# A change to a kernel

A Trainium2 kernel in Tile. Each change is traced through the code before it is run; then its result is given, and at the end why.

## The inputs

From the reference program:

~~~python
D_MODEL = 2048
BATCH = 1
SEQ = 512
DEPTH = 1
DEC_BATCH = 8
DEC_SEQ = 16
PAST_LEN = 512
CHUNK = 64
QBLOCK = 128
HEAD_DIM = 128
SB_HEADS = 6
BAND_HEADS = 6
MEM_HEADS = 4
SB_WIDTH = SB_HEADS * HEAD_DIM
BAND_WIDTH = BAND_HEADS * HEAD_DIM
MEM_WIDTH = MEM_HEADS * HEAD_DIM
N_MEM = 256
BAND_LEFT_CHUNKS = 8
BAND_ROWS = BAND_LEFT_CHUNKS * CHUNK
MAX_REL = 256
IN_WIDTH = 4 * SB_WIDTH + 4 * BAND_WIDTH + 2 * MEM_WIDTH + 3 * D_MODEL
RMS_EPS = 1e-6
NEG_INF = -1e30
kernel_name = "sandwich_gated_stickbreak_chunkband_stream_step"
_drawn_inputs = setup_inputs
def setup_inputs(seed: int = 0) -> dict:
    key = jax.random.key(seed)
    ks = jax.random.split(key, 24)
    nrm = lambda k, shape, scale: jax.random.normal(k, shape, jnp.float32) * scale
    band_rows = min(BAND_ROWS, PAST_LEN)
    return {
        'x_prompt': nrm(ks[0], (BATCH, SEQ, D_MODEL), 1.0),
        'x_sample': nrm(ks[1], (DEC_BATCH, DEC_SEQ, D_MODEL), 1.0),
        'cache_sb_k': nrm(ks[2], (DEPTH, DEC_BATCH, PAST_LEN, SB_HEADS, HEAD_DIM), 1.0),
        'cache_sb_v': nrm(ks[3], (DEPTH, DEC_BATCH, PAST_LEN, SB_HEADS, HEAD_DIM), 1.0),
        'cache_band_k': nrm(ks[4], (DEPTH, DEC_BATCH, band_rows, BAND_HEADS, HEAD_DIM), 1.0),
        'cache_band_v': nrm(ks[5], (DEPTH, DEC_BATCH, band_rows, BAND_HEADS, HEAD_DIM), 1.0),
        'cache_mem_k': nrm(ks[6], (DEPTH, DEC_BATCH, N_MEM, MEM_HEADS, HEAD_DIM), 1.0),
        'cache_mem_v': nrm(ks[7], (DEPTH, DEC_BATCH, N_MEM, MEM_HEADS, HEAD_DIM), 1.0),
        'mem_prompt': nrm(ks[8], (BATCH, N_MEM, D_MODEL), 1.0),
        'g_pre': 1.0 + nrm(ks[9], (DEPTH, D_MODEL), 0.02),
        'w_in': nrm(ks[10], (DEPTH, D_MODEL, IN_WIDTH), D_MODEL ** -0.5),
        'rel_bias': nrm(ks[11], (DEPTH, BAND_HEADS, 2 * MAX_REL + 1), 0.1),
        'g_mem': 1.0 + nrm(ks[12], (DEPTH, D_MODEL), 0.02),
        'w_mem_kv': nrm(ks[13], (DEPTH, D_MODEL, 2 * MEM_WIDTH), D_MODEL ** -0.5),
        'w_up_sb': nrm(ks[14], (DEPTH, SB_WIDTH, D_MODEL), SB_WIDTH ** -0.5),
        'w_up_band': nrm(ks[15], (DEPTH, BAND_WIDTH, D_MODEL), BAND_WIDTH ** -0.5),
        'w_up_mem': nrm(ks[16], (DEPTH, MEM_WIDTH, D_MODEL), MEM_WIDTH ** -0.5),
        'w_out': nrm(ks[17], (DEPTH, D_MODEL, D_MODEL), D_MODEL ** -0.5),
        'g_post': 1.0 + nrm(ks[18], (DEPTH, D_MODEL), 0.02),
    }
def setup_inputs(seed=0):
    import zlib
    import numpy as np
    out = dict(_drawn_inputs(seed))
    spreads = {}
    factors = {'rel_bias': 4.855, 'g_mem': 2.902, 'g_post': 4.021}
    for name, (base, spread) in spreads.items():
        noise = np.random.default_rng([zlib.crc32(name.encode()), seed]).standard_normal(out[name].shape)
        drawn = base * np.exp(spread * noise) if base else spread * noise
        out[name] = __import__('jax').numpy.asarray(drawn.astype(out[name].dtype))
    for name, factor in factors.items():
        out[name] = (out[name] * factor).astype(out[name].dtype)
    return out
~~~

## The kernel

This version passes the check below. Parts that the changes do not touch are left out, as marked.

~~~python
from contextlib import ExitStack
import concourse.bass as bass
import concourse.tile as tile
from concourse import mybir
from concourse.masks import make_identity
from concourse._compat import with_exitstack
F32 = mybir.dt.float32
F32R = mybir.dt.float32r
AF = mybir.ActivationFunctionType
ALU = mybir.AluOpType
AX = mybir.AxisListType
PSUM = bass.MemoryType.PSUM
DRAM = bass.MemoryType.DRAM
P = 128
D = 2048
KB = D // P
KH = KB // 2
TP = 512
NB = 8
TS = 16
NT = TP + NB * TS
HF = NT // 2
PAST = 512
NMEM = 256
REL = 256
EXT = 656
# ... lines 27 to 35 stand in the diff
    ctx: ExitStack,
    tc: tile.TileContext,
    x_prompt, x_sample, cache_sb_k, cache_sb_v, cache_band_k, cache_band_v,
    cache_mem_k, cache_mem_v, mem_prompt, g_pre, w_in, rel_bias, g_mem, w_mem_kv,
    w_up_sb, w_up_band, w_up_mem, w_out, g_post,
    y_p, y_s, sbk_p, sbv_p, bdk_p, bdv_p, mk_p, mv_p, sbk_s, sbv_s, bdk_s, bdv_s,
# ... lines 42 to 48 stand in the diff
    pw = ctx.enter_context(tc.tile_pool(name="pw", bufs=2))
    const = ctx.enter_context(tc.tile_pool(name="const", bufs=1))
    xs = ExitStack()
    xpool = xs.enter_context(tc.tile_pool(name="xpool", bufs=1, side="right"))
    dpool = ctx.enter_context(tc.tile_pool(name="dpool", bufs=1, space=DRAM))
    ident = const.tile([P, P], F32, name="ident")
    make_identity(nc, ident)
    msb = const.tile([P, P], F32, name="msb")
    nsb = const.tile([P, P], F32, name="nsb")
    xq = [[tuple(xpool.tile([P, KH, HF], F32R, name=f"x{n}{i}{j}") for n in "hl") for j in range(2)] for i in range(2)]
# ... lines 59 to 64 stand in the diff
            return [(t_, prompt[t * P:(t + 1) * P])]
        rows = [32 * (b % 4) + TS * (b // 4) for b in range(NB)]
        return [(t_[r:r + TS], sample[b * TS:(b + 1) * TS]) for b, r in enumerate(rows)]
    def stream_order(ap):
        return ap.rearrange("p (j a i) -> p a j i", a=2, i=TS)
    def split(hi, lo, src):
        ACT.copy(hi, src)
        DVE.tensor_tensor(lo, src, hi.bitcast(F32), op=ALU.subtract)
    class Slab:
        def __init__(self, tiles, step):
            self.tiles, self.step = tiles, step
        def __getitem__(self, at):
            return self.tiles[at[1] // self.step][:, at[1] % self.step]
    def parts_of(srcs, pool=None, bufs=None):
        hs, ls = [], []
        for src in srcs:
            shape = list(src.shape)
            wh = (pool or pw).tile(shape, F32R, tag="wh", name="wh", bufs=bufs or B["wh"])
            wl = (pool or pw).tile(shape, F32R, tag="wl", name="wl", bufs=bufs or B["wl"])
            split(wh, wl, src)
            hs.append(wh)
            ls.append(wl)
        step = srcs[0].shape[1]
        return Slab(hs, step), Slab(ls, step)
    def load_w(src, shape, pool=None, bufs=None):
        raw = pw.tile(shape, F32, tag="wr", name="wr", bufs=B["wr"])
        SP.dma_start(raw, src)
        step = 512 // shape[2]
        return parts_of([raw[:, k:min(k + step, shape[1])] for k in range(0, shape[1], step)], pool, bufs)
# ... lines 94 to 99 left out
        DVE.tensor_tensor(q, r, r, op=ALU.mult)
        DVE.tensor_tensor(q, q, v, op=ALU.mult)
        DVE.tensor_scalar(q, q, -0.5, 1.5, op0=ALU.mult, op1=ALU.add)
        DVE.tensor_tensor(r, r, q, op=ALU.mult)
        return r
    psx = ExitStack()
    ps_acc = psx.enter_context(tc.tile_pool(name="ps_acc", bufs=2, space=PSUM))
    ps_a = psx.enter_context(tc.tile_pool(name="ps_a", bufs=4, space=PSUM))
    def bank(name):
        return ps_a.tile([P, 512], F32, tag="pa", name=name)
    def mm3(out, ah, al, bh, bl, start, stop):
        PE.matmul(out, ah, bh, start=start, stop=False)
        PE.matmul(out, ah, bl, start=False, stop=False)
        PE.matmul(out, al, bh, start=False, stop=stop)
    def proj(w, col, kn, src, acc, half=8):
        for k0 in range(0, kn, half):
            n = min(half, kn - k0)
            wh, wl = load_w(w[k0 * P:(k0 + n) * P, col:col + P].rearrange("(k p) c -> p k c", p=P), [P, n, P])
            for k in range(n):
                bh, bl = src(k0 + k)
                first, last = k0 + k == 0, k0 + k == kn - 1
                for a, b, f, l in ((wh, bh, True, False), (wh, bl, False, False), (wl, bh, False, True)):
                    for s in range(2):
                        PE.matmul(acc[:, s, :HF], a[:, k], b[s],
                                  start=first and f, stop=last and l)
    def x_src(k):
        h, l = ([xq[k // KH][j][n][:, k % KH] for j in range(2)] for n in range(2))
        return h, l
    def new_acc():
        return ps_acc.tile([P, 2, 512], F32, tag="acc", name="acc")
    def halves(t):
        return t.rearrange("p (s n) -> p s n", s=2)
    with ExitStack() as m0:
        pm = m0.enter_context(tc.tile_pool(name="pm", bufs=1))
# ... lines 134 to 148 left out
        tp = bank("tp")
# ... lines 150 to 154 left out
        for k0 in range(0, KB, 2):
            tp = bank("tp").rearrange("p (k n) -> p k n", k=2)
# ... lines 157 to 166 left out
        POOL.affine_select(mtmp, mtmp, pattern=[[-TS, NB], [-1, TS]], compare_op=ALU.is_gt,
                           fill=0.0, base=0, channel_multiplier=1)
        POOL.affine_select(mtmp, mtmp, pattern=[[TS, NB], [0, TS]], compare_op=ALU.is_ge,
                           fill=0.0, base=TS - 1, channel_multiplier=-1)
# ... lines 171 to 178 left out
        def norm_x(t):
# ... lines 180 to 185 left out
            for kg in range(4):
                tp = bank("tp")
# ... lines 188 to 205 left out
        for cb in range(2):
            acc = new_acc()
            for k0 in range(0, KB, 2):
                wh, wl = load_w(w_kv[k0 * P:(k0 + 2) * P, cb * 512:(cb + 1) * 512]
                                .rearrange("(k p) c -> p k c", p=P), [P, 2, 512])
                for kk in range(2):
                    k = k0 + kk
                    for t in range(2):
                        c = slice(t * P, (t + 1) * P)
                        mm3(acc[:, t], mh[:, k, c], ml[:, k, c], wh[:, kk], wl[:, kk], k == 0, k == KB - 1)
                for f in extra.get(cb * 8 + k0 // 2, ()):
                    f()
            kv = pm.tile([P, 2, 512], F32, tag="kv", name="kv")
            for t in range(2):
# ... lines 220 to 227 stand in the diff
        for t in (qm, wTm):
            POOL.memset(t, 0.0)
        return qm, wTm
    def masked(t, lead):
        ap = t[:, 0, 0, 0:TS] if lead else t[:, 0, 0:TS]
        part = list(ap.ap[0])
        n = (lead or 1) * 4
        return bass.AP(tensor=ap.tensor, offset=ap.offset, ap=[part, [64, n], [48, 2], [1, TS]])
    def ext_ap(h, off, dims):
        t = rext_d[h:h + 1, off:off + 1]
        return bass.AP(tensor=t.tensor, offset=t.offset, ap=dims)
    def interleave(*gens):
        gens = list(gens)
        while gens:
            for g in list(gens):
                try:
# ... lines 244 to 317 stand in the diff
                qb = 2 * pair + ql_
                nk = (qb + 1) * P
                n = max(256, nk)
# ... lines 321 to 329 stand in the diff
                        POOL.affine_select(t[:, nk - P:nk], t[:, nk - P:nk], pattern=[[-1, P]],
                                           compare_op=ALU.is_gt, fill=f, base=0, channel_multiplier=1)
                    stick(b, e, nk)
                else:
                    DVE.scalar_tensor_tensor(b[:, :nk], s[:, :nk], SCALE, strip[:, 0:nk][:, ::-1],
                                             op0=ALU.mult, op1=ALU.add)
                    softmax(b[:, :nk], b[:, :nk])
                yield
                tp = bank("tp")
                for kb in range(qb + 1):
                    PE.transpose(tp[:, kb * P:(kb + 1) * P], b[:, kb * P:(kb + 1) * P], ident)
                cc = slice(ql_ * P, (ql_ + 1) * P)
                split(wth[:, :qb + 1, cc], wtl[:, :qb + 1, cc], tp[:, :nk].rearrange("p (k n) -> p k n", n=P))
                yield
            o = bank("o")
            for kb in range(nkb):
                mm3(o[:, :256], vh[:, kb], vl[:, kb], wth[:, kb], wtl[:, kb], kb == 0, kb == nkb - 1)
            c = slice(pair * 256, pair * 256 + 256)
            DVE.tensor_tensor(sg[:, c], o[:, :256], sg[:, c], op=ALU.mult)
            yield
    def stick(b, e, n):
        DVE.tensor_tensor_scan(e[:, 0:n][:, ::-1], e[:, 0:n][:, ::-1], e[:, 0:n][:, ::-1], 1.0,
                               op0=ALU.mult, op1=ALU.bypass)
        DVE.tensor_tensor(b[:, 0:n - 1], b[:, 0:n - 1], e[:, 1:n], op=ALU.mult)
    def softmax(p, s, scale=1.0):
        t = pa.tile([P, 3], F32, tag="sm", name="sm", bufs=4)
        DVE.tensor_reduce(t[:, 0:1], s, op=ALU.max, axis=AX.X, negate=True)
        if scale != 1.0:
            DVE.tensor_scalar(t[:, 0:1], t[:, 0:1], scale, None, op0=ALU.mult)
        ACT.activation(p, s, AF.Exp, bias=t[:, 0:1], scale=scale, accum_out=t[:, 1:2])
        DVE.reciprocal(t[:, 2:3], t[:, 1:2])
# ... lines 361 to 367 stand in the diff
            mm3(s[:, :NMEM], qh[:, c], ql[:, c], kh, kl, True, True)
            b = pa.tile([P, NMEM], F32, tag="b", name="b", bufs=B["b"])
            softmax(b, s[:, :NMEM], SCALE)
            yield
            tp = bank("tp")
            for kb in range(2):
                PE.transpose(tp[:, kb * P:(kb + 1) * P], b[:, kb * P:(kb + 1) * P], ident)
            split(wth[:, :, c], wtl[:, :, c], tp[:, :NMEM].rearrange("p (k n) -> p k n", n=P))
            yield
        o = bank("o")
# ... lines 378 to 385 stand in the diff
        def load_v(b):
# ... lines 387 to 418 stand in the diff
            POOL.tensor_tensor(b[:, TP:], b[:, TP:], msb, op=ALU.mult)
            DVE.tensor_tensor(e[:, TP:], e[:, TP:], nsb, op=ALU.max)
            stick(b, e, NT)
        elif kind == "bd":
            for src, c, st in ((s, slice(0, TP), strips[0]), (s2[:, :P], slice(TP, NT), strips[1])):
                DVE.scalar_tensor_tensor(b[:, c], src, SCALE, st[:, ::-1], op0=ALU.mult, op1=ALU.add)
            softmax(b, b)
        else:
            softmax(b[:, :nc_], s[:, :nc_], SCALE)
# ... lines 428 to 440 stand in the diff
        yield
        steps = [(par, kb) for par in range(2) for kb in range(nkb)]
        if new:
            steps = ["new"] + steps
        for i, st in enumerate(steps):
            for j in range(4):
                if st == "new":
                    l, r = wn[:, 32 * j:32 * j + 32], vn
                else:
                    par, kb = st
                    l, r = wTm[:, kb, j, par * 32:par * 32 + 32], vcs[4 * par + j][:, kb]
                PE.matmul(o[32 * j:32 * j + 32, :P], l, r, start=i == 0, stop=i == len(steps) - 1,
                          tile_position=(0, 32 * j))
# ... lines 454 to 476 stand in the diff
            st3 = pa.tile([P, P], F32, tag="st3", name="st3")
            for bb in range(NB):
                SP.dma_start(st3[bb * TS:(bb + 1) * TS], ext_ap(h, 112, [[1, TS], [0, NB], [1, TS]]))
            for base, cm, step in ((TS - P, 1, TS), (P - 1, -1, -TS)):
# ... lines 481 to 625 stand in the diff
        r = po.tile([P, NT], F32, tag="or", name="or", bufs=2)
        SP.dma_start(r, osg_d[i])
        hh = po.tile([P, NT], F32R, tag="oh", name="oh")
        ll = po.tile([P, NT], F32R, tag="ol", name="ol")
        split(hh, ll, r)
        return hh, ll
    def o_src(k):
        return [[t[:, j * HF:(j + 1) * HF] for j in range(2)] for t in parts[k]]
    def up(i):
        w_up, nh, i0 = branches[i // KB]
# ... lines 636 to 639 left out
        sig = po.tile([P, NT], F32, tag="sig", name="sig")
        SP.dma_start(sig, sig_d[i])
        acc = new_acc()
        proj(w_up[0], j * P, nh, o_src, acc)
        if i < KB:
            DVE.tensor_tensor(halves(merged[:, j]), acc[:, :, :HF], halves(sig), op=ALU.mult)
        else:
            DVE.tensor_tensor(halves(sig), acc[:, :, :HF], halves(sig), op=ALU.mult)
# ... lines 648 to 658 stand in the diff
    SP.dma_start(gpb, g_post[0:1, :].to_broadcast([P, D]))
    yt = [py.tile([P, D], F32, name=f"yt{t}") for t in range(5)]
    ssq = py.tile([P, 5, 4], F32, name="ssq")
    for cb in range(4):
        cs = slice(cb * 512, (cb + 1) * 512)
        accs = [ps_y.tile([P, 512], F32, tag="ya", name="ya") for _ in range(5)]
        def w_slab(k0, *where):
            return load_w(w_o[k0 * P:(k0 + 2) * P, cs].rearrange("(k p) c -> p k c", p=P), [P, 2, 512], *where)
        def mm(t, k0, wh, wl):
# ... lines 668 to 677 left out
        for k0 in range(0, KB - 2 * late, 2):
            wh, wl = w_slab(k0)
# ... lines 680 to 715 left out
def kernel(**inputs):
# ... lines 717 to 721 left out
    for name in _INS:
        a = np.ascontiguousarray(inputs[name])
        arrays[f"in_{name}_dram"] = a
        args.append(nc.dram_tensor(f"in_{name}_dram", a.shape, mybir.dt.from_np(a.dtype), kind="ExternalInput").ap())
    for i, shape in enumerate(_OUTS):
        args.append(nc.dram_tensor(f"out_{i}_dram", shape, F32, kind="ExternalOutput").ap())
# ... lines 728 to 731 left out
~~~

## The check

Each version is built for the chip and then run in the instruction-level simulator with its race detector on. The run must end, and the outputs must be finite and agree with the reference within bounds. A version can fail by a data race, a semaphore race, a deadlock, NaN or inf, wrong values, a read of memory that it has not written, or a refusal by the build. The simulator fills memory that was never written with NaN and refuses most reads of bytes that still belong to an earlier tile. Tile gives a tile its slot at its first write; tiles of one tag take their slots in the order in which the code first writes them, while other ready work may be reordered; a deadlock over slots is found when the kernel is built.

## Change 1, to the kernel above

~~~diff
--- before.py
+++ after.py
@@ -27,9 +27,10 @@
 EPS = 1e-6
 NEG = -1e30
 SCALE = 128.0 ** -0.5
-B = dict(wr=3, wh=4, wl=4, kc=2, kt=4, vc=8, sg=3, b=1, e=1, raw=1, q=1, k=1, v=1, wt=1)
+B = dict(wr=3, wh=4, wl=4, kc=3, kt=3, vc=6, sg=3, b=2, q=2, v=1, wt=1, nat=1)
 LATE = 4
 FIRST = 4
+LAST = 24
 C_SB, C_BD, C_MM, C_GATE = 0, 3072, 6144, 7168
 @with_exitstack
 def stream_step_kernel(
@@ -42,7 +43,6 @@
 ):
     nc = tc.nc
     PE, ACT, DVE, POOL, SP = nc.tensor, nc.scalar, nc.vector, nc.gpsimd, nc.sync
-    KQ = SP
     x_p = x_prompt[0]
     x_s = x_sample.rearrange("b t d -> (b t) d")
     w_in, w_kv, w_o = w_in[0], w_mem_kv[0], w_out[0]
@@ -59,6 +59,10 @@
     rext_d = dpool.tile([6, EXT], F32, name="rext_d")
     kv_d = dpool.tile([NMEM, 1024], F32, name="kv_d")
     osg_d = [dpool.tile([P, NT], F32, name=f"osg_d{i}") for i in range(16)]
+    b12_d = [dpool.tile([P, KH, HF], F32, name=f"b12_d{i}") for i in range(2)]
+    sg_d = [dpool.tile([P, NT], F32, name=f"sg_d{i}") for i in range(16)]
+    q_d, k_d, v_d = ([tuple(dpool.tile([P, TP], F32, name=f"{n}{c}_d{i}") for c in "hl")
+                      + (dpool.tile([P, P], F32, name=f"{n}s_d{i}"),) for i in range(m)] for n, m in (("q", 16), ("k", 12), ("v", 12)))
     sig_d = [dpool.tile([P, NT], F32, name=f"sig_d{i}") for i in range(3 * KB)]
     def blocks(t_, prompt, sample, t):
         if t < 4:
@@ -220,8 +224,221 @@
                 ACT.activation(kv[:, t], acc[:, t], AF.Copy, scale=mr[t])
             POOL.dma_start((mk_p, mv_p)[cb].rearrange("l b (t p) h e -> p (l b t) (h e)", p=P), kv)
             POOL.dma_start(kv_d[:, cb * 512:(cb + 1) * 512].rearrange("(t p) c -> p t c", p=P), kv)
-    br = ExitStack()
-    stg = br.enter_context(tc.tile_pool(name="stg", bufs=3))
+    def operand(n, pool):
+        return tuple(pool.tile([P, KH, HF], F32R, name=f"t{c}{n}") for c in "hl")
+    def put_sig(i, sig):
+        ACT.dma_start(sig_d[i], sig)
+    gs = ExitStack()
+    stg = xs.enter_context(tc.tile_pool(name="stg", bufs=4))
+    tpool = gs.enter_context(tc.tile_pool(name="tpool", bufs=1, reuse_waits="tile"))
+    b11, b12, b21, b22 = xq[0][0], xq[0][1], xq[1][0], xq[1][1]
+    def gate(i):
+        acc = new_acc()
+        proj(w_in, C_GATE + i * P, KB, x_src, acc)
+        sig = stg.tile([P, NT], F32, tag="o", name="sig")
+        ACT.activation(halves(sig), acc[:, :, :HF], AF.Sigmoid)
+        put_sig(i, sig)
+    for d, t in zip(b12_d, b12):
+        ACT.dma_start(d, t.bitcast(F32))
+    t1, t2, t4 = (operand(n, tpool) for n in (1, 2, 4))
+    t3 = b12
+    sw = gs.enter_context(tc.tile_pool(name="sw", bufs=1, reuse_waits="tile"))
+    def flat():
+        return sw.tile([P, TP], F32, tag="nat", name="nat", bufs=B["nat"])
+    def whole(q, k, t):
+        DVE.tensor_tensor(t, q[0][:, k].bitcast(F32), q[1][:, k].bitcast(F32), op=ALU.add)
+        return t
+    def minus(to, k, a, b):
+        DVE.tensor_tensor(b, a, b, op=ALU.subtract)
+        split(to[0][:, k], to[1][:, k], b)
+    def sums(k):
+        r = stg.tile([P, NT], F32, tag="o", name="r")
+        r0, r1 = r[:, :HF], r[:, HF:]
+        r2 = flat()[:, :HF]
+        whole(b11, k, r0), whole(b12, k, r1), whole(b22, k, r2)
+        minus(t1, k, r1, r0)
+        minus(t2, k, r2, r0)
+        minus(t4, k, whole(b21, k, r1), r0)
+    for i in range(FIRST):
+        gate(i)
+        for k in range(KH * i // FIRST, KH * (i + 1) // FIRST):
+            sums(k)
+    def sums3():
+        for k in range(KH):
+            r = stg.tile([P, NT], F32, tag="o", name="r")
+            minus(t3, k, whole(b22, k, r[:, :HF]), whole(b12, k, r[:, HF:]))
+    psx.close()
+    psb = ExitStack()
+    ps_q = psb.enter_context(tc.tile_pool(name="ps_q", bufs=8, space=PSUM, reuse_waits="tile"))
+    def qbank(name):
+        return ps_q.tile([P, 512], F32, tag="q", name=name)
+    def load_quads(col):
+        raws = []
+        for h in range(2):
+            for c in range(2):
+                pool, n = ((pw, "wr"), (sw, "wr2"))[c]
+                t = pool.tile([P, 4, 2 * P], F32, tag=n, name=n, bufs=B["wr"])
+                r = (h * KH + c * 4) * P
+                last = SP.dma_start(t, w_in[r:r + 4 * P, col:col + 2 * P].rearrange("(k p) c -> p k c", p=P))
+                raws.append(t)
+        with tc.issue_after(last.ins if hasattr(last, "ins") else last):
+            cut_keys(6)
+        return [[[raws[2 * h + c][:, :, b * P:(b + 1) * P] for c in range(2)] for h in range(2)] for b in range(2)]
+    def pieces(t):
+        return [t[:, 4 * c:4 * c + 4] for c in range(2)]
+    LO, HI = slice(0, HF), slice(HF, NT)
+    class Gate:
+        def __init__(self, i):
+            self.i = i
+        def part(self, o, c, src):
+            ACT.activation(o[:, c], src, AF.Sigmoid)
+        def whole(self, o):
+            ACT.activation(o, o, AF.Sigmoid)
+        def done(self, o, q):
+            put_sig(self.i, o)
+    class Silu:
+        def __init__(self, to):
+            self.to = to
+        def part(self, o, c, src):
+            t = sw.tile([P, HF], F32, tag="sm", name="sm")
+            ACT.activation(t, src, AF.Sigmoid)
+            DVE.tensor_tensor(o[:, c], src, t, op=ALU.mult)
+        def whole(self, o):
+            for c in (LO, HI):
+                self.part(o, c, o[:, c])
+        def done(self, o, q):
+            SP.dma_start(self.to, o)
+    def two_parts(o, to):
+        h = flat()
+        split(h.bitcast(F32R), o.bitcast(F32R), o)
+        ACT.dma_start(to[0], h)
+        SP.dma_start(to[1], o)
+    class Queries:
+        def __init__(self, to):
+            self.to = to
+        def part(self, o, c, src):
+            if src.tensor is not o.tensor:
+                ACT.copy(o[:, c], src)
+        def whole(self, o):
+            pass
+        def done(self, o, q):
+            q.dma_start(self.to[2], o[:, TP:])
+            two_parts(o[:, :TP], self.to)
+    def natural_new(o, outs):
+        ns = sw.tile([P, P], F32, tag="ns", name="ns")
+        POOL.tensor_copy(ns.rearrange("p (a j i) -> p a j i", a=2, i=TS), stream_order(o[:, TP:]))
+        t = qbank("tn")
+        PE.transpose(t[:, :P], ns, ident)
+        new = sw.tile([P, P], F32, tag="new", name="new")
+        ACT.copy(new, t[:, :P])
+        ACT.dma_start(outs, new)
+        return ns, new
+    class Keys(Queries):
+        def __init__(self, to, outp, outs):
+            self.to, self.outp, self.outs = to, outp, outs
+        def done(self, o, q):
+            nat = flat()
+            DVE.transpose(nat, o[:, :TP])
+            for a in range(4):
+                SP.dma_start(self.outp[:, 32 * a:32 * a + 32].rearrange("(c i) j -> i c j", i=32),
+                             nat[32 * a:32 * a + 32].rearrange("p (c j) -> p c j", j=32))
+            ns, _ = natural_new(o, self.outs)
+            ACT.dma_start(self.to[2], ns)
+            two_parts(o[:, :TP], self.to)
+    class Values(Keys):
+        def done(self, o, q):
+            t0 = qbank("t0")
+            for t in range(4):
+                PE.transpose(t0[:, t * P:(t + 1) * P], o[:, t * P:(t + 1) * P], ident)
+            nat = o[:, :TP]
+            ACT.copy(nat, t0)
+            ACT.dma_start(self.outp.rearrange("(t p) e -> p t e", p=P), nat.rearrange("p (t e) -> p t e", t=4))
+            _, new = natural_new(o, self.outs)
+            ACT.dma_start(self.to[2], new)
+            two_parts(nat, self.to)
+    def comb(eng, a, b, op):
+        t = sw.tile([P, KH, P], F32, tag="ws", name="ws", bufs=3)
+        for c, o in enumerate(pieces(t)):
+            eng.tensor_tensor(o, a[c], b[c], op=op)
+        return pieces(t)
+    def product(bank_, w, x, first):
+        wh, wl = parts_of(w)
+        for k in range(KH):
+            for n, (a, b) in enumerate(((wh, x[0]), (wh, x[1]), (wl, x[0]))):
+                PE.matmul(bank_, a[:, k], b[:, k], start=first and k == 0 and n == 0, stop=k == KH - 1 and n == 2,
+                          skip_group_check=not first)
+    def add(t, q):
+        DVE.tensor_tensor(t, t, q, op=ALU.add)
+    def block_pair(col, e0, e1, before_t3=lambda: None):
+        (a11, a12), (a21, a22) = load_quads(col)
+        o0, o1 = (stg.tile([P, NT], F32, tag="o", name="o") for _ in range(2))
+        s1 = comb(POOL, a21, a22, ALU.add)
+        s2 = comb(POOL, s1, a11, ALU.subtract)
+        s3 = comb(POOL, a11, a21, ALU.subtract)
+        qa, qb = qbank("qa")[:, :HF], qbank("qb")[:, :HF]
+        product(qa, a11, b11, True)
+        ACT.copy(o0[:, LO], qa)
+        product(qb, a12, b21, True)
+        add(o0[:, LO], qb)
+        product(qa, s2, t2, False)
+        ACT.copy(o0[:, HI], qa)
+        qc = qbank("qc")[:, :HF]
+        product(qc, s1, t1, True)
+        ACT.copy(o1[:, HI], qc)
+        s4 = s2
+        for a, b in zip(a12, s2):
+            POOL.tensor_tensor(b, a, b, op=ALU.subtract)
+        product(qc, s4, b22, False)
+        add(o0[:, HI], qc)
+        before_t3()
+        product(qa, s3, t3, False)
+        add(o1[:, HI], qa)
+        e0.whole(o0)
+        e0.done(o0, SP)
+        product(qa, a22, t4, False)
+        e1.part(o1, HI, o1[:, HI])
+        e1.part(o1, LO, qa)
+        e1.done(o1, ACT)
+    def tokens(t):
+        return t.rearrange("l b t h e -> (l b t) h e")
+    caches = [(cache_sb_k, h) for h in range(6)] + [(cache_band_k, h) for h in range(6)] \
+        + [(cache_mem_k, h) for h in range(4)]
+    kx_d, cuts = [], []
+    for i, (t, h) in enumerate(caches):
+        n = t.shape[2]
+        kx_d.append([dpool.tile([P, 2 * n], F32, name=f"kx{i}_{b}") for b in range(NB // 2)])
+        cuts += [(kx_d[i][b], t[0, 2 * b:2 * b + 2, :, h], a) for b in range(NB // 2) for a in range(4)]
+    cuts = cuts[-64:] + cuts[:-64]
+    def cut_keys(n):
+        for to, src, a in cuts[:n]:
+            SP.dma_start(to[32 * a:32 * a + 32].rearrange("p (c i) -> p c i", i=32),
+                         src[:, :, 32 * a:32 * a + 32].rearrange("b (c j) i -> j (b c) i", j=32))
+        del cuts[:n]
+    jobs = []
+    for h in range(0, 4, 2):
+        jobs.append((C_MM + 512 + h * P, *(Silu(sg_d[12 + g]) for g in (h, h + 1))))
+        jobs.append((C_MM + h * P, *(Queries(q_d[12 + g]) for g in (h, h + 1))))
+    for c0, i0, (kp, vp, ks, vs) in ((C_SB, 0, (sbk_p, sbv_p, sbk_s, sbv_s)), (C_BD, 6, (bdk_p, bdv_p, bdk_s, bdv_s))):
+        for h in range(0, 6, 2):
+            hs = (h, h + 1)
+            jobs.append((c0 + 2304 + h * P, *(Silu(sg_d[i0 + g]) for g in hs)))
+            jobs.append((c0 + 1536 + h * P, *(Values(v_d[i0 + g], tokens(vp)[:, g], tokens(vs)[:, g]) for g in hs)))
+            jobs.append((c0 + h * P, *(Queries(q_d[i0 + g]) for g in hs)))
+            jobs.append((c0 + 768 + h * P, *(Keys(k_d[i0 + g], tokens(kp)[:, g], tokens(ks)[:, g]) for g in hs)))
+    for i in range(FIRST, 3 * KB - LAST, 2):
+        jobs.append((C_GATE + i * P, Gate(i), Gate(i + 1)))
+    for n, job in enumerate(jobs):
+        block_pair(*job, *([sums3] if n == 0 else []))
+    gs.close()
+    psb.close()
+    for t, d in zip(b12, b12_d):
+        SP.dma_start(t.bitcast(F32), d)
+    psc = ExitStack()
+    ps_g = psc.enter_context(tc.tile_pool(name="ps_c", bufs=3, space=PSUM, reuse_waits="tile"))
+    ps_s = psc.enter_context(tc.tile_pool(name="ps_s", bufs=2, space=PSUM, reuse_waits="tile"))
+    ps_a = psc.enter_context(tc.tile_pool(name="ps_d", bufs=3, space=PSUM, reuse_waits="tile"))
+    def sbank(name):
+        return ps_s.tile([P, 512], F32, tag="ps", name=name)
     def zero_padded(nkb):
         qm = pa.tile([P, 4, 64], F32, name="qm")
         wTm = pa.tile([P, nkb, 4, 64], F32, name="wTm")
@@ -244,74 +461,29 @@
                     next(g)
                 except StopIteration:
                     gens.remove(g)
-    def head_q(w, col, need_new=True):
-        acc = new_acc()
-        proj(w_in, col, KB, x_src, acc)
-        qh = pa.tile([P, TP], F32R, tag="qh", name="qh", bufs=B["q"])
-        ql = pa.tile([P, TP], F32R, tag="ql", name="ql", bufs=B["q"])
-        for d, c in ((slice(0, HF), acc[:, 0, :HF]), (slice(HF, TP), acc[:, 1, :TP - HF])):
-            split(qh[:, d], ql[:, d], c)
-        qs = acc[:, 1, HF - P:HF]
-        qr = None
-        if need_new:
-            qr = pa.tile([P, P], F32, tag="qr", name="qr")
-            ACT.copy(qr, qs)
+    def head_split(src, name, shape, bufs):
+        h, l = (pa.tile(shape, F32R, tag=name + n, name=name + n, bufs=bufs) for n in "hl")
+        split(h, l, src)
+        return h, l
+    def query(qs):
         DVE.tensor_copy(masked(qm, 0), qs.rearrange("p (j a i) -> p j a i", j=4, a=2))
-        return qh, ql, qr
-    def natural_new(src, outs, name):
-        ns = pa.tile([P, P], F32, tag=name + "T", name=name + "T")
-        POOL.tensor_copy(ns.rearrange("p (a j i) -> p a j i", a=2, i=TS), stream_order(src[:, TP:]))
-        new = pa.tile([P, P], F32, tag=name, name=name)
-        t1 = bank("t1")
-        PE.transpose(t1[:, :P], ns, ident)
-        ACT.copy(new, t1[:, :P])
-        POOL.dma_start(outs, new)
-        return new, ns
-    def head_k(col, outp, outs):
-        acc = new_acc()
-        proj(w_in, col, KB, x_src, acc)
-        kr = pa.tile([P, NT], F32, tag="rawT", name="kr", bufs=B["raw"])
-        ACT.copy(halves(kr), acc[:, :, :HF])
-        kh = pa.tile([P, TP], F32R, tag="kh", name="kh", bufs=B["k"])
-        kl = pa.tile([P, TP], F32R, tag="kl", name="kl", bufs=B["k"])
-        split(kh, kl, kr[:, :TP])
-        nat = pa.tile([P, TP], F32, tag="nat", name="natk")
-        DVE.transpose(nat, kr[:, :TP])
-        for a in range(4):
-            KQ.dma_start(outp[:, 32 * a:32 * a + 32].rearrange("(c i) j -> i c j", i=32),
-                         nat[32 * a:32 * a + 32].rearrange("p (c j) -> p c j", j=32))
-        _, kn = natural_new(kr, outs, "kn")
-        return kn, kh, kl
-    def head_v(col, outp, outs):
-        acc = new_acc()
-        proj(w_in, col, KB, x_src, acc)
-        vt = pa.tile([P, NT], F32, tag="rawT", name="vt", bufs=B["raw"])
-        ACT.copy(halves(vt), acc[:, :, :HF])
-        nat = pa.tile([P, 4, P], F32, tag="nat", name="nat")
-        t0 = bank("t0")
-        for t in range(4):
-            PE.transpose(t0[:, t * P:(t + 1) * P], vt[:, t * P:(t + 1) * P], ident)
-        DVE.tensor_copy(nat, t0.rearrange("p (t n) -> p t n", t=4))
-        POOL.dma_start(outp.rearrange("(t p) e -> p t e", p=P), nat)
-        vn, _ = natural_new(vt, outs, "vn")
-        vh = pa.tile([P, 4, P], F32R, tag="vh", name="vh", bufs=B["v"])
-        vl = pa.tile([P, 4, P], F32R, tag="vl", name="vl", bufs=B["v"])
-        split(vh, vl, nat)
-        return vn, vh, vl
-    def head_g(col):
-        acc = new_acc()
-        proj(w_in, col, KB, x_src, acc)
+    def load_two(d, n, bufs):
+        t = [pa.tile([P, TP], F32R, tag=n + c, name=n + c, bufs=bufs) for c in "hl"]
+        t.append(pa.tile([P, P], F32, tag=n + "s", name=n + "s", bufs=2))
+        for to, src in zip(t, d):
+            SP.dma_start(to.bitcast(F32), src)
+        return (t[0], t[1]), t[2]
+    def load_gate(i):
         sg = pa.tile([P, NT], F32, tag="sg", name="sg", bufs=B["sg"])
-        ACT.activation(halves(sg), acc[:, :, :HF], AF.Sigmoid)
-        DVE.tensor_tensor(halves(sg), acc[:, :, :HF], halves(sg), op=ALU.mult)
+        SP.dma_start(sg, sg_d[i])
         return sg
-    def w_tiles():
-        return (pa.tile([P, 1024], F32R, tag="wth", name="wth", bufs=B["wt"]), pa.tile([P, 1024], F32R, tag="wtl", name="wtl", bufs=B["wt"]))
+    def w_tiles(nkb, n):
+        return (pa.tile([P, nkb, n], F32R, tag=f"wt{c}{nkb}", name="wt" + c) for c in "hl")
     def causal_prompt(q, k, v, sg, kind, strip):
         qh, ql, kh, kl, vh, vl = *q, *k, *v
         for pair in (1, 0):
             nkb = 2 * pair + 2
-            wth, wtl = (t.rearrange("p (k n) -> p k n", n=256) for t in w_tiles())
+            wth, wtl = w_tiles(nkb, 256)
             POOL.memset(wth[:, nkb - 1, 0:P].bitcast(F32), 0.0)
             POOL.memset(wtl[:, nkb - 1, 0:P].bitcast(F32), 0.0)
             for ql_ in (1, 0):
@@ -321,9 +493,9 @@
                 c = slice(qb * P, (qb + 1) * P)
                 s = bank("s")
                 mm3(s[:, :n], qh[:, c], ql[:, c], kh[:, :n], kl[:, :n], True, True)
-                b = pa.tile([P, NT], F32, tag="b", name="b", bufs=B["b"])
+                b = pa.tile([P, TP], F32, tag="b", name="b", bufs=B["b"])
                 if kind == "sb":
-                    e = pa.tile([P, NT], F32, tag="e", name="e", bufs=B["e"])
+                    e = pa.tile([P, TP], F32, tag="e", name="e", bufs=B["b"])
                     ACT.activation(b[:, :nk], s[:, :nk], AF.Sigmoid, scale=SCALE)
                     ACT.activation(e[:, :nk], s[:, :nk], AF.Sigmoid, scale=-SCALE)
                     for t, f in ((b, 0.0), (e, 1.0)):
@@ -361,7 +533,7 @@
         DVE.tensor_scalar(p, p, t[:, 2:3], None, op0=ALU.mult)
     def mem_prompt_att(q, k, v, sg):
         qh, ql, kh, kl, vh, vl = *q, *k, *v
-        wth, wtl = (t.rearrange("p (k n) -> p k n", n=512) for t in w_tiles())
+        wth, wtl = (t.rearrange("p k n -> p (k n)").rearrange("p (k n) -> p k n", n=512) for t in w_tiles(4, 256))
         for qb in range(4):
             c = slice(qb * P, (qb + 1) * P)
             s = bank("s")
@@ -378,8 +550,8 @@
         for kb in range(2):
             mm3(o, vh[:, kb], vl[:, kb], wth[:, kb], wtl[:, kb], kb == 0, kb == 1)
         DVE.tensor_tensor(sg[:, :TP], o, sg[:, :TP], op=ALU.mult)
-    def sample_att(ck, cv, qr, kr, vn, sg, kind, strips):
-        nkb = ck.shape[1] // P
+    def sample_att(kx, cv, qr, kr, vn, sg, kind, strips):
+        nkb = cv.shape[1] // P
         nc_ = nkb * P
         new = kind != "mm"
         vcs = {}
@@ -387,32 +559,27 @@
             t = pa.tile([P, nkb, P], F32, tag="vc", name="vc", bufs=B["vc"])
             SP.dma_start(t, cv[b].rearrange("(k p) e -> p k e", p=P))
             return t
-        def load_k(b):
-            t = pa.tile([P, 2 * nc_ // 32, 32], F32, tag="kc", name="kc", bufs=B["kc"])
-            for a in range(4):
-                SP.dma_start(t[32 * a:32 * a + 32],
-                             ck[b:b + 2, :, 32 * a:32 * a + 32].rearrange("b (c j) i -> j (b c) i", j=32))
-            return t.rearrange("p c i -> p (c i)")
-        s = bank("s")
+        s = sbank("s")
         for par in range(2):
-            kts = []
-            for j in range(0, 4, 2):
-                kc = load_k(4 * par + j)
-                for h in range(2):
+            for j0 in range(0, 4, 2):
+                kts = []
+                for j in (j0, j0 + 1):
+                    st = 4 * par + j
+                    kc = pa.tile([P, nc_], F32, tag="kc", name="kc", bufs=B["kc"])
+                    SP.dma_start(kc, kx[st // 2][:, st % 2 * nc_:(st % 2 + 1) * nc_])
                     kt = pa.tile([P, nc_], F32, tag="kt", name="kt", bufs=B["kt"])
-                    DVE.transpose(kt, kc[:, h * nc_:(h + 1) * nc_])
+                    DVE.transpose(kt, kc)
                     kts.append(kt)
-                    yield
-            for j in range(4):
-                PE.matmul(s[32 * j:32 * j + 32, :nc_], qm[:, j, par * 32:par * 32 + 32], kts[j],
-                          start=par == 0, stop=par == 1, tile_position=(0, 32 * j))
-            yield
-        b = pa.tile([P, NT if new else nc_], F32, tag="b", name="b", bufs=B["b"])
+                for j, kt in zip((j0, j0 + 1), kts):
+                    PE.matmul(s[32 * j:32 * j + 32, :nc_], qm[:, j, par * 32:par * 32 + 32], kt,
+                              start=par == 0, stop=par == 1, tile_position=(0, 32 * j))
+                yield
+        b = pa.tile([P, NT if new else nc_], F32, tag="bs", name="bs")
         if new:
-            s2 = bank("s2")
+            s2 = sbank("s2")
             PE.matmul(s2[:, :P], qr, kr, start=True, stop=True)
         if kind == "sb":
-            e = pa.tile([P, NT], F32, tag="e", name="e", bufs=B["e"])
+            e = pa.tile([P, NT], F32, tag="es", name="es")
             for src, c in ((s, slice(0, TP)), (s2[:, :P], slice(TP, NT))):
                 ACT.activation(b[:, c], src, AF.Sigmoid, scale=SCALE)
                 ACT.activation(e[:, c], src, AF.Sigmoid, scale=-SCALE)
@@ -428,13 +595,13 @@
         yield
         for b_ in range(NB):
             vcs[b_] = load_v(b_)
-        tp = bank("tp")
+        tp = sbank("tp")
         for kb in range(nkb):
             PE.transpose(tp[:, kb * P:(kb + 1) * P], b[:, kb * P:(kb + 1) * P], ident)
         ACT.copy(masked(wTm, nkb), tp[:, :nc_].rearrange("p (j a i) -> p j a i", a=2, i=TS))
-        o = bank("o")
+        o = sbank("o")
         if new:
-            t2 = bank("t2")
+            t2 = sbank("t2")
             PE.transpose(t2[:, :P], b[:, TP:], ident)
             wn = pa.tile([P, P], F32, tag="wn", name="wn")
             DVE.tensor_copy(wn, t2[:, :P])
@@ -454,23 +621,19 @@
         on = pa.tile([P, P], F32, tag="on", name="on")
         ACT.copy(on, o[:, :P])
         yield
-        t3 = bank("t3")
+        t3 = sbank("t3")
         PE.transpose(t3[:, :P], on, ident)
         DVE.tensor_tensor(sg[:, TP:], t3[:, :P], sg[:, TP:], op=ALU.mult)
-    def spill(osg, i):
-        POOL.dma_start(osg_d[i], osg)
-    def tokens(t):
-        return t.rearrange("l b t h e -> (l b t) h e")
     def causal_head(i):
-        kind, h, c0 = ("sb", i, C_SB) if i < 6 else ("bd", i - 6, C_BD)
-        ck, cv = ((cache_sb_k, cache_sb_v), (cache_band_k, cache_band_v))[i // 6]
-        kp, vp, ks, vs = ((sbk_p, sbv_p, sbk_s, sbv_s), (bdk_p, bdv_p, bdk_s, bdv_s))[i // 6]
-        strip, strips = None, None
+        kind, h = ("sb", i) if i < 6 else ("bd", i - 6)
+        cv = (cache_sb_v, cache_band_v)[i // 6]
+        strip = None
         if kind == "bd":
-            strip = pa.tile([P, 512], F32, tag="strip", name="strip")
+            strip = pa.tile([P, 512], F32, tag="e", name="strip", bufs=B["b"])
             SP.dma_start(strip, ext_ap(h, 0, [[1, P], [1, 512]]))
             POOL.memset(strip[0:64, 0:64], NEG)
-            st1 = pa.tile([P, 512], F32, tag="st1", name="st1")
+        def sample_strips():
+            st1 = pa.tile([P, 512], F32, tag="es", name="st1")
             for bb in range(NB):
                 SP.dma_start(st1[bb * TS:(bb + 1) * TS], ext_ap(h, 128, [[1, TS], [1, 512]]))
             st2 = pa.tile([P, P], F32, tag="st2", name="st2")
@@ -481,145 +644,71 @@
                 POOL.affine_select(st3, st3, pattern=[[step, NB], [0, TS]], compare_op=ALU.is_ge,
                                    fill=NEG, base=base, channel_multiplier=cm)
             POOL.tensor_copy(st2.rearrange("p (a j i) -> p a j i", a=2, i=TS), stream_order(st3))
-            strips = (st1, st2)
-        sg = head_g(c0 + 2304 + h * P)
-        vn, vh, vl = head_v(c0 + 1536 + h * P, tokens(vp)[:, h], tokens(vs)[:, h])
-        qh, ql, qr = head_q(w_in, c0 + h * P)
-        kr, kh, kl = head_k(c0 + 768 + h * P, tokens(kp)[:, h], tokens(ks)[:, h])
-        interleave(
-            causal_prompt((qh, ql), (kh, kl), (vh, vl), sg, kind, strip),
-            sample_att(ck[0, :, :, h], cv[0, :, :, h], qr, kr, vn, sg, kind, strips))
-        spill(sg, i)
+            return st1, st2
+        sg = load_gate(i)
+        (q, qs), (k, kn), (v, vn) = (load_two(d[i], n, B[c]) for d, n, c in ((q_d, "q", "q"), (k_d, "k", "q"), (v_d, "v", "v")))
+        v = tuple(t.rearrange("p (t e) -> p t e", t=4) for t in v)
+        def sample():
+            query(qs)
+            yield from sample_att(kx_d[i], cv[0, :, :, h], qs, kn, vn, sg, kind, sample_strips() if kind == "bd" else None)
+            POOL.dma_start(osg_d[i], sg)
+        return causal_prompt(q, k, v, sg, kind, strip), sample()
     def mem_head(h):
-        vn = pa.tile([P, 2, P], F32, tag="nat", name="vnm")
-        kn = pa.tile([P, 2, P], F32, tag="rawT", name="knm", bufs=B["raw"])
+        i = 12 + h
+        kv = pa.tile([P, 2, 2, P], F32, tag="es", name="kvm")
+        kn, vn = kv[:, 0], kv[:, 1]
         for t, o in ((kn, 0), (vn, 512)):
             SP.dma_start(t, kv_d[:, o + h * P:o + (h + 1) * P].rearrange("(t p) e -> p t e", p=P))
-        vh = pa.tile([P, 2, P], F32R, tag="vh", name="vh", bufs=B["v"])
-        vl = pa.tile([P, 2, P], F32R, tag="vl", name="vl", bufs=B["v"])
-        split(vh, vl, vn)
-        sg = head_g(C_MM + 512 + h * P)
-        qh, ql, _ = head_q(w_in, C_MM + h * P, need_new=False)
+        sg = load_gate(i)
+        q, qs = load_two(q_d[i], "q", B["q"])
+        v = head_split(vn, "v", [P, 2, P], B["v"])
         tp = bank("tp")
         for t in range(2):
             PE.transpose(tp[:, t * P:(t + 1) * P], kn[:, t], ident)
-        kh = pa.tile([P, NMEM], F32R, tag="kh", name="kh", bufs=B["k"])
-        kl = pa.tile([P, NMEM], F32R, tag="kl", name="kl", bufs=B["k"])
-        split(kh, kl, tp[:, :NMEM])
-        interleave(
-            mem_prompt_att((qh, ql), (kh, kl), (vh, vl), sg),
-            sample_att(cache_mem_k[0, :, :, h], cache_mem_v[0, :, :, h], None, None, None, sg, "mm", None))
-        spill(sg, 12 + h)
+        k = head_split(tp[:, :NMEM], "k", [P, NMEM], B["q"])
+        def sample():
+            query(qs)
+            yield from sample_att(kx_d[i], cache_mem_v[0, :, :, h], None, None, None, sg, "mm", None)
+            POOL.dma_start(osg_d[i], sg)
+        return mem_prompt_att(q, k, v, sg), sample()
+    def late_gate(i):
+        acc = [ps_g.tile([P, 512], F32, tag="g", name="g")[:, :HF] for _ in range(2)]
+        for k0 in (8, 0):
+            wh, wl = load_w(w_in[k0 * P:(k0 + 8) * P, C_GATE + i * P:C_GATE + (i + 1) * P]
+                            .rearrange("(k p) c -> p k c", p=P), [P, 8, P])
+            for k4 in (0, 4):
+                for s in range(2):
+                    for k in range(k4, k4 + 4):
+                        h, l = x_src(k0 + k)
+                        for n, (a, b) in enumerate(((wh, h), (wh, l), (wl, h))):
+                            PE.matmul(acc[s], a[:, k], b[s], start=(k0, k, n) == (8, 0, 0), stop=(k0, k, n) == (0, 7, 2))
+        sig = stg.tile([P, NT], F32, tag="o", name="sig")
+        for s, c in enumerate((LO, HI)):
+            ACT.activation(sig[:, c], acc[s], AF.Sigmoid)
+        put_sig(i, sig)
+    def last_on_pe():
+        return next(i for i in reversed(nc.cur_bb.bb.instructions) if i.engine == PE.engine)
+    heads = [("mm", h) for h in range(4)] + [("sb", h) for h in range(6)] + [("bd", h) for h in range(6)]
     with tc.tile_pool(name="att", bufs=1, reuse_waits="tile") as pa:
         qm, wTm = zero_padded(4)
-        for h in range(6):
-            causal_head(h)
-            causal_head(6 + h)
-    gs = ExitStack()
-    tpool = gs.enter_context(tc.tile_pool(name="tpool", bufs=1, reuse_waits="tile"))
-    b11, b12, b21, b22 = xq[0][0], xq[0][1], xq[1][0], xq[1][1]
-    def operand(n, pool):
-        return tuple(pool.tile([P, KH, HF], F32R, name=f"t{c}{n}") for c in "hl")
-    def whole(q, k, name):
-        t = tpool.tile([P, HF], F32, tag=name, name=name)
-        DVE.tensor_tensor(t, q[0][:, k].bitcast(F32), q[1][:, k].bitcast(F32), op=ALU.add)
-        return t
-    def minus(to, k, a, b):
-        DVE.tensor_tensor(b, a, b, op=ALU.subtract)
-        split(to[0][:, k], to[1][:, k], b)
-    def put_sig(i, sig):
-        ACT.dma_start(sig_d[i], sig)
-    def gate(i):
-        acc = new_acc()
-        proj(w_in, C_GATE + i * P, KB, x_src, acc)
-        sig = stg.tile([P, NT], F32, tag="sig", name="sig")
-        ACT.activation(halves(sig), acc[:, :, :HF], AF.Sigmoid)
-        put_sig(i, sig)
-    t1, t2 = operand(1, tpool), operand(2, tpool)
-    def sums(k):
-        r0, r1, r2 = whole(b11, k, "r0"), whole(b12, k, "r1"), whole(b22, k, "r2")
-        minus(t1, k, r1, r0)
-        minus(t2, k, r2, r0)
-    with tc.tile_pool(name="attm", bufs=1, reuse_waits="tile") as pa:
-        qm, wTm = zero_padded(2)
-        for h in range(4):
-            mem_head(h)
-        for i in range(FIRST):
-            gate(i)
-        for k in range(KH):
-            sums(k)
-    tpool2 = gs.enter_context(tc.tile_pool(name="tpool2", bufs=1, reuse_waits="tile"))
-    t3, t4 = b12, operand(4, tpool2)
-    for to, x, y in ((t3, b22, b12), (t4, b21, t2)):
-        for k in range(KH):
-            n = k % 2
-            minus(to, k, whole(x, k, "r2"), whole(y, k, f"r{n}"))
-    sw = gs.enter_context(tc.tile_pool(name="sw", bufs=1, reuse_waits="tile"))
-    def load_quads(col):
-        raws = []
-        for h in range(2):
-            for c in range(2):
-                pool, n = ((pw, "wr"), (sw, "wr2"))[c]
-                t = pool.tile([P, 4, 2 * P], F32, tag=n, name=n, bufs=B["wr"])
-                r = (h * KH + c * 4) * P
-                SP.dma_start(t, w_in[r:r + 4 * P, col:col + 2 * P].rearrange("(k p) c -> p k c", p=P))
-                raws.append(t)
-        return [[[raws[2 * h + c][:, :, b * P:(b + 1) * P] for c in range(2)] for h in range(2)] for b in range(2)]
-    def pieces(t):
-        return [t[:, 4 * c:4 * c + 4] for c in range(2)]
-    def gate_pair(i):
-        (a11, a12), (a21, a22) = load_quads(C_GATE + i * P)
-        def comb(eng, a, b, op):
-            t = sw.tile([P, KH, P], F32, tag="ws", name="ws", bufs=3)
-            for c, o in enumerate(pieces(t)):
-                eng.tensor_tensor(o, a[c], b[c], op=op)
-            return pieces(t)
-        def product(bank_, w, x, first):
-            wh, wl = parts_of(w)
-            for k in range(KH):
-                for n, (a, b) in enumerate(((wh, x[0]), (wh, x[1]), (wl, x[0]))):
-                    PE.matmul(bank_, a[:, k], b[:, k], start=first and k == 0 and n == 0, stop=k == KH - 1 and n == 2,
-                              skip_group_check=not first)
-        def half():
-            return bank("q")[:, :HF]
-        o0, o1 = (stg.tile([P, NT], F32, tag="sig", name="sig") for _ in range(2))
-        lo, hi = slice(0, HF), slice(HF, NT)
-        def add(t, q):
-            DVE.tensor_tensor(t, t, q, op=ALU.add)
-        s1 = comb(POOL, a21, a22, ALU.add)
-        s2 = comb(POOL, s1, a11, ALU.subtract)
-        s3 = comb(POOL, a11, a21, ALU.subtract)
-        qa, qb = half(), half()
-        product(qa, a11, b11, True)
-        ACT.copy(o0[:, lo], qa)
-        product(qb, a12, b21, True)
-        add(o0[:, lo], qb)
-        product(qa, s2, t2, False)
-        ACT.copy(o0[:, hi], qa)
-        qc = half()
-        product(qc, s1, t1, True)
-        ACT.copy(o1[:, hi], qc)
-        s4 = s2
-        for a, b in zip(a12, s2):
-            POOL.tensor_tensor(b, a, b, op=ALU.subtract)
-        product(qc, s4, b22, False)
-        add(o0[:, hi], qc)
-        product(qa, s3, t3, False)
-        add(o1[:, hi], qa)
-        ACT.activation(o0, o0, AF.Sigmoid)
-        put_sig(i, o0)
-        product(qa, a22, t4, False)
-        ACT.activation(o1[:, hi], o1[:, hi], AF.Sigmoid)
-        ACT.activation(o1[:, lo], qa, AF.Sigmoid)
-        put_sig(i + 1, o1)
-    for i in range(FIRST, 3 * KB, 2):
-        gate_pair(i)
-    gs.close()
+        before = ()
+        for i, (kind, h) in enumerate(heads + [(None, None)]):
+            mark = last_on_pe()
+            now = mem_head(h) if kind == "mm" else causal_head(h + 6 * (kind == "bd")) if kind else ()
+            interleave(*now[:1], *before)
+            before = now[1:]
+            with tc.issue_after(mark):
+                for n in range(LAST * i // 17, LAST * (i + 1) // 17):
+                    late_gate(3 * KB - LAST + n)
+    psc.close()
     xs.close()
+    psd, br = ExitStack(), ExitStack()
+    ps_acc = psd.enter_context(tc.tile_pool(name="ps_e", bufs=4, space=PSUM, reuse_waits="tile"))
     gpool = ctx.enter_context(tc.tile_pool(name="gpool", bufs=1, side="right", reuse_waits="tile"))
+    gh, gl = (gpool.tile([P, KB, NT], F32R, name=n) for n in ("gh", "gl"))
     pm = br.enter_context(tc.tile_pool(name="mraw", bufs=1, reuse_waits="tile"))
-    po = br.enter_context(tc.tile_pool(name="osgp", bufs=6, reuse_waits="tile"))
     merged = pm.tile([P, KB, NT], F32, name="merged")
+    po = br.enter_context(tc.tile_pool(name="osgp", bufs=7, reuse_waits="tile"))
     branches = ((w_up_sb, 6, 0), (w_up_band, 6, 6), (w_up_mem, 4, 12))
     parts = {}
     def load_o(i):
@@ -648,11 +737,11 @@
             POOL.tensor_tensor(merged[:, j], merged[:, j], sig, op=ALU.add)
     for i in range(3 * KB):
         up(i)
-    gh, gl = (gpool.tile([P, KB, NT], F32R, name=n) for n in ("gh", "gl"))
-    for j in range(KB):
-        split(gh[:, j], gl[:, j], merged[:, j])
+        if i >= 2 * KB:
+            j = i % KB
+            split(gh[:, j], gl[:, j], merged[:, j])
     br.close()
-    psx.close()
+    psd.close()
     py = ctx.enter_context(tc.tile_pool(name="py", bufs=1, reuse_waits="tile"))
     ps_y = ctx.enter_context(tc.tile_pool(name="ps_y", bufs=8, space=PSUM, reuse_waits="tile"))
     gpb = py.tile([P, D], F32, name="gpb")
~~~

### Trace

1. The hunks, in order.
- Constants: `B` becomes kc=3, kt=3, vc=6, b=2, q=2, nat=1; `LAST = 24` is new; `KQ` goes.
- DRAM tiles: `b12_d`, `sg_d`, `q_d/k_d/v_d` are added.
- Main hunk: `stg` (tag "o", 4 slots), `tpool`, `sw`, an 8-bank pool `ps_q`, `block_pair` over a `jobs` list, and `kx_d`/`cuts`/`cut_keys`. Then PSUM pools of 3+2+3 banks.
- Head helpers: projections are replaced by `load_two`, `load_gate`, `head_split`, and `w_tiles` with tags per nkb.
- `sample_att`: keys come from `kx`, banks from `sbank`, tags "bs"/"es".
- Head drivers: generators; the sample part of one head runs with the prompt part of the next; `late_gate` is added.
- Tail: `ps_e` has 4 two-bank slots, `gh/gl` are allocated earlier and split inside the `up` loop.

2. SBUF in the job phase, bytes per partition. xpool is 8 x 8 x 320 x 4 = 81920. tpool has six such operands, 61440. pw is wr 12288 + wh 8192 + wl 8192 = 28672. sw is nat 2048 + sm 1280 + ns 512 + new 512 + ws 12288 + wr2 12288 = 28928. stg is 10240. The three printed const tiles are 1536. The sum is 212736. The Trainium skill's SBUF page gives about 208 KiB usable (about 212,800), leaving about 100. Const tiles on unprinted lines cannot be added, so this is tight but not shown to overflow.

3. SBUF in the attention phase. xpool, pw, const and stg make 122368, which leaves about 90,400. att: qm 1024, wTm 4096, kc and kt 6144 each, vc 12288, sg 7680, b and e 8192, qh/ql/kh/kl 16384, vh/vl 4096, qs/ks/vs 3072, wt4 8192, wt2 4096, bs and es 5120, sm 128, wn/on/st2/st3 2048. That is 88704, and it fits by about 1,700.

4. PSUM. `psx` (2x2+4 = 8 banks) closes before `ps_q` (8). `psb` closes before 3+2+3 = 8. `psc` closes before `ps_e` (4x2 = 8). No pool overflows.

5. Does `sbank` with 2 slots deadlock? First writes in code order are s, s2, tp, t2, o, t3, since `o = sbank("o")` is first written by the step matmuls, after the t2 transpose. tp and t2 take the slots of s and s2 after these have been read; o and t3 take the two that `ACT.copy(masked(wTm...` and `DVE.tensor_copy(wn, t2...` free. Each release precedes the need.

6. Does vc=6 with eight `load_v` calls deadlock? Tiles 6 and 7 need tiles 0 and 1 released. `steps` has `for par in range(2) for kb in range(nkb)`, so the last use of `vcs[0..3]` comes before any use of `vcs[4..7]`, and those matmuls need neither tile 6 nor 7. Other ready work may go ahead of the held loads, so no cycle is printed.

7. kc and kt with 3 slots: two kt tiles are held per `j0` trip and both matmuls follow directly. Closed by `for j, kt in zip((j0, j0 + 1), kts)`.

8. Is `b12` safe as `t3`? `sums` reads `b12` in the FIRST gates; `sums3` writes it in job 0 just before `product(qa, s3, t3, False)`. Jobs read b11, b21, b22, t1, t2, t3, t4 only. It is saved beforehand by `ACT.dma_start(d, t.bitcast(F32))` and restored before `late_gate` reads `x_src`. Tile orders these accesses by tile.

9. Accumulation without a new start: qa gets a11·b11 with start, is copied to o0, then takes s2·t2, s3·t3 and a22·t4 on top. qb and qc are other tiles and so other banks. The Trainium skill's PSUM page says a matmul without first_mm adds where the bit is set; qa's own first product set those columns. Closed.

10. "es" has one slot. `kvm` is consumed inside the `mem_head` call by `split` and the transposes; the sb `e` and the bd `st1` are first written only when their sample generator runs. No two of them are held in a circle. `strip` takes one of the two "e" slots, and bd prompts write no `e`.

11. Who writes `q_d`, `k_d`, `v_d`, `sg_d`? Jobs for h = 0, 2 (mem) and 0, 2, 4 (sb, bd) name both g of each pair, so q_d and sg_d 0..15 and k_d and v_d 0..11 are covered. `late_gate` covers sig_d 24..47; FIRST covers 0..3; the job range 4..23 covers the rest.

12. Who writes `kx_d`? Its sole writer is `SP.dma_start(to[32 * a:32 * a + 32]...` in `cut_keys`. The list is `for b in range(NB // 2) for a in range(4)`: 4 x 4 = 16 cuts a head, over 16 heads, so 256 cuts. `cuts[-64:] + cuts[:-64]` puts the four mem heads first.

13. How many are issued? `cut_keys(6)` stands once in `load_quads`, which `block_pair` calls once. Jobs: mem 2 trips x 2 = 4; sb and bd 2 x 3 trips x 4 = 24; gates `range(FIRST, 3 * KB - LAST, 2)` = range(4, 24, 2), 10. That is 38 jobs, so 38 x 6 = 228 cuts. First trip: cuts 0..5 of the order, mem head 12. Middle trip, job 19: cuts 114..119, which is 50..55 of the causal part, head 3. Last trip, job 37: cuts 222..227, causal 158..163, heads 9 and 10.

14. Is the rest flushed? After the loop come `gs.close()`, `psb.close()` and the b12 restore; `cut_keys` is defined in this change and no other added line calls it. 28 cuts stay in the list: causal 164..191. Head 10 begins at 160, so only `kx10_0` (160..163) is complete. `kx10_1..3` and `kx11_0..3` have no writer.

15. Are these read? Heads 10 and 11 are bd h=4 and h=5. `sample_att(kx_d[i], ...)` runs `SP.dma_start(kc, kx[st // 2][:, ...])` for st 0..7. For head 10 at st=2 this reads `kx10_1`, seven tiles in all by the end of head 11. No ordering supplies these bytes; the fault is present on every schedule.

16. The tail: `split(gh[:, j], gl[:, j], merged[:, j])` for i >= 32 follows the last addition to that j in `up(i)`. Closed.

17. Ranking: slots, banks and accumulation close, and the tight space sum is not shown to exceed. The certain fault is the shortfall of 28 key copies. It should be met as a read of DRAM tiles that were never written, at bd head 4 in the sample attention, or at the build if the missing write is noticed there. NaN in the scores would be its consequence if the read itself were let through.

Verdict before the run: it reads memory that it has not written, or goes out of bounds (chance of passing: 4 in 100).

### Result

The version produced NaN or inf.

~~~text
NonfiniteError: kx10_1_1678 has 65536 nan elements, 100%
~~~

## Trying a fix

Steps 12 to 15 found this. `kx10_1` is the unwritten tile, and 65536 is 128 x 512, the half read at st=2. The repair tried here issues all 256 cuts within the 38 jobs: `cut_keys(6)` is too small, and 7 is the least count per job that suffices.

~~~diff
--- before.py
+++ after.py
@@ -283,5 +283,5 @@
                 raws.append(t)
         with tc.issue_after(last.ins if hasattr(last, "ins") else last):
-            cut_keys(6)
+            cut_keys(7)
         return [[[raws[2 * h + c][:, :, b * P:(b + 1) * P] for c in range(2)] for h in range(2)] for b in range(2)]
     def pieces(t):
~~~

38 x 7 is 266, so all 256 cuts are issued: 36 jobs take 252, the next takes 4 and the last takes none. Slicing and deleting an emptied list is harmless, and every `kx` tile then has its four writers. No tile or slot is added. The new risks are an empty `issue_after` block in the last job and a fault behind head 10, such as in the tail. Both look small, and heads 6 to 9 take the same path as heads 10 and 11. Chance of passing: 86 in 100.

The patched version passed the check.

The pass confirms that seven cuts per job empty the list, and that no further fault that the check can see was hidden behind head 10. It also ran the last job's empty `issue_after` block without harm. The patch cures the fault: it supplies the missing writes, and adds only the cuts that were due. It gives up no part of the change, and no other place needs mending. The patched version was not run on a chip.

## Why change 1 failed

The check's own statement decides the case: memory never written holds NaN. A DRAM tile filled by a list of copies is wholly written only if every copy in the list is issued and has landed before the read. Before the change `load_k` read the key cache itself, so no such copy was needed. By the code a chip would be harmed as well: two band heads would score against whatever those DRAM bytes held (not run).

The trace in hindsight. The cause was reached before the run. Steps 12 to 15 decided it, and recounted they hold, as do the byte sums of steps 2 and 3. Step 17 expected the read of unwritten DRAM to be reported, with NaN "if the read itself were let through"; the run reported NaN instead, in the tile that is read, not in the scores. So step 17 and the verdict had the right fault and place but missed the kind of report. Step 2 left the const tiles on unprinted lines open; that the failing version was built and ran shows that the space sufficed, and that no deadlock over slots stood behind steps 5, 6 and 10. The patched version passed with one number changed, so this was the one fault that the check could see.

To carry over. When a change spreads a list of copies over a loop at a fixed number per trip, multiply trips by that number, compare with the list's length, and look for a flush of the remainder before the first read.
